# A change to a kernel

A Trainium2 kernel in Tile. Each change is traced through the code before it is run; then its result is given, and at the end why.

## The inputs

From the reference program:

~~~python
D_MODEL = 1024
BATCH = 1
SEQ = 512
DEPTH = 1
FOX_HEADS = 8
FOX_HEAD_DIM = 64
FOX_WIDTH = FOX_HEADS * FOX_HEAD_DIM
DIFF_HEADS = 4
DIFF_QK_DIM = 64
DIFF_V_DIM = 2 * DIFF_QK_DIM
DIFF_WIDTH = DIFF_HEADS * DIFF_V_DIM
BRANCH_WIDTH = 512
N_BRANCHES = 2
BLOCK_Q = 128
ROPE_THETA = 10000.0
NORM_EPS = 1e-6
SUBLN_EPS = 1e-5
SPLIT_SIZES = [
    FOX_WIDTH,
    FOX_WIDTH,
    FOX_WIDTH,
    FOX_HEADS,
    FOX_WIDTH,
    DIFF_HEADS * 2 * DIFF_QK_DIM,
    DIFF_HEADS * 2 * DIFF_QK_DIM,
    DIFF_WIDTH,
    DIFF_WIDTH,
    N_BRANCHES * D_MODEL,
]
N_IN = sum(SPLIT_SIZES)
SPLIT_POINTS = [int(v) for v in np.cumsum(SPLIT_SIZES)[:-1]]
MEM_LEN = 256
A_HEADS = 8
A_HEAD_DIM = 64
A_WIDTH = A_HEADS * A_HEAD_DIM
MOBA_BLOCK = 256
MOBA_TOPK = 3
Q_BLOCK = 128
G_HEADS = 4
G_WIDTH = D_MODEL - A_WIDTH
G_HEAD_V = G_WIDTH // G_HEADS
G_KEY_WIDTH = G_WIDTH // 2
G_HEAD_K = G_KEY_WIDTH // G_HEADS
G_GATE_RANK = 16
G_GATE_NORM = 16.0
G_CHUNK = 64
X_HEADS = 4
def setup_inputs(seed=0):
    out = dict(first_inputs(seed))
    for name, value in second_inputs(seed + 1).items():
        if name != "x":
            out[name + "_2"] = value
    return out
def setup_inputs(seed=0):
    import zlib
    import numpy as np
    out = dict(_drawn_inputs(seed))
    spreads = {}
    factors = {'b_gate_2': 3.925,
     'g_norm_2': 4.151,
     'norm_xattn_2': 8.0,
     'norm_mem_2': 8.0,
     'norm_mlp_2': 6.568}
    for name, (base, spread) in spreads.items():
        noise = np.random.default_rng([zlib.crc32(name.encode()), seed]).standard_normal(out[name].shape)
        drawn = base * np.exp(spread * noise) if base else spread * noise
        out[name] = __import__('jax').numpy.asarray(drawn.astype(out[name].dtype))
    for name, factor in factors.items():
        out[name] = (out[name] * factor).astype(out[name].dtype)
    return out
~~~

## The kernel

This version passes the check below. Parts that the changes do not touch are left out, as marked.

~~~python
import math
from bisect import bisect_right
from contextlib import ExitStack
import numpy as np
import concourse.bass as bass
import concourse.tile as tile
from concourse import mybir
from concourse._compat import with_exitstack
from concourse.masks import make_identity
F32 = mybir.dt.float32
F32R = mybir.dt.float32r
U8 = mybir.dt.uint8
# ... lines 13 to 17 left out
P = 128
T = 512
D = 1024
NT = T // P
BIG = 1e30
HUGE = 3e38
LEVELS = (64, 32, 16, 8, 4, 2, 1)
NWIN = 640
IDLE, LOG, DEPS, WR, STALL = [], [], {}, {}, []
class Event:
    def __init__(self):
        self.at = None
class Pool:
    def __init__(self, pe, pool, bufs):
        self.pe, self.pool, self.bufs, self.rings = pe, pool, bufs, {}
    def __enter__(self):
        self.tiles = self.pool.__enter__()
# ... lines 35 to 39 left out
    def tile(self, shape, dtype, **args):
        z = self.tiles.tile(shape, dtype, **args)
        self.pe.place(z, self.rings.setdefault(args.get("tag", args["name"]), []), args.get("bufs", self.bufs))
        return z
class Weave:
# ... lines 45 to 53 left out
        return Pool(self, self.tc.tile_pool(**args), args["bufs"])
    def place(self, tile, ring, bufs):
        self.catch_up()
        ring.append(ring[-bufs] if len(ring) >= bufs else np.full((2, 4, max(4096, math.prod(tile.shape[1:]))), self.floor))
        self.cells[tile.name] = ring[-1]
        self.fresh[tile.name] = (self.turns.setdefault(id(ring), [0.0]))
    def _cell(self, ap):
# ... lines 61 to 64 left out
        row = ap.ap[0][0] or math.prod(t.shape[1:])
        p0, off = divmod(ap.offset, math.prod(t.shape[1:]))
        q0, q1 = p0 // 32, (p0 + ap.ap[0][1] + 31) // 32
        c = c[:, q0:q1, off:]
        return np.lib.stride_tricks.as_strided(
            c, (2, q1 - q0, *[n for _, n in ap.ap[1:]]), (*c.strides[:2], *[8 * s for s, _ in ap.ap[1:]]))
# ... lines 71 to 92 left out
    def _trace(self, i):
# ... lines 94 to 106 left out
        turns = [self.fresh.pop(a.tensor.name) for a in outs if a.tensor.name in self.fresh]
# ... lines 108 to 144 left out
    def settle(self):
        self.catch_up()
        for z in self.order.values():
            z.sort(key=lambda x: x[:2])
            for (_, _, a), (_, _, b) in zip(z, z[1:]):
# ... lines 150 to 156 left out
    def until(self, *aps):
        self.catch_up()
        return max(0.0, max(self._cell(a)[0].max() for a in aps) + self.IN["PE"] - self.now)
    def free(self, bank):
        return self._cell(bank).max() + self.IN["PE"] if bank is not None else 0.0
    def _chain(self, cost, o, *ins):
        self.catch_up()
        i = self.nc.cur_bb.bb.instructions[-1]
        if self.last is not None:
# ... lines 166 to 179 left out
    def mm(self, o, lhsT, rhs, start, stop):
        self.nc.tensor.matmul(o, lhsT, rhs, start=start, stop=stop)
        n, m = o.free_size(), o.partition_size()
        if rhs.dtype == F32R:
            cost = max(n / 2.4, 53.0)
        else:
            cost = 4 * max(n / 2.4, 27.0)
        self._chain(cost, o, lhsT, rhs)
    def mm3(self, o, lh, ll, rh, rl, start, stop):
        self.mm(o, lh, rh, start, False)
        self.mm(o, lh, rl, False, False)
        self.mm(o, ll, rh, False, stop)
# ... lines 192 to 197 left out
    def run(self):
        while self.streams:
            soonest = None
            for item in list(self.streams):
                gen, at, ev = item
                if ev is not None:
                    if ev.at is None:
                        continue
                    at = ev.at
                if at <= self.now:
# ... lines 208 to 213 left out
                soonest = at if soonest is None else min(soonest, at)
            else:
                assert soonest is not None, "streams wait for each other"
# ... lines 217 to 220 left out
def two_block_kernel(ctx: ExitStack, tc: tile.TileContext, a: dict, out: bass.AP):
# ... lines 222 to 229 left out
    wts = ctx.enter_context(pe.pool(name="wts", bufs=4))
# ... lines 231 to 235 left out
    def bank():
        pe.catch_up()
        i = min((z for z in range(8) if z not in taken.values()), key=lambda z: (pe.free(banks[z]), given[z]))
        z = psum.tile([P, 512], F32, tag=f"b{i}", name=f"b{i}")
        taken[z.name], given[i], banks[i] = i, max(given) + 1, z[:, :]
        return z
    def room(n=1):
        pe.catch_up()
        return max(0.0, sorted(pe.free(banks[z]) for z in range(8) if z not in taken.values())[n - 1] - pe.now)
    def put(z):
        taken.pop(z.name)
# ... lines 247 to 253 left out
    def ev(name):
        return events.setdefault(name, Event())
    def done(name):
        ev(name).at = pe.now + pe.after()
    def split(h, l, src, scale=None):
        hf = h.bitcast(F32)
        if scale is None:
            nc.scalar.copy(h, src)
            nc.vector.tensor_tensor(l, src, hf, op=ALU.subtract)
        else:
            nc.scalar.activation(h, src, AF.Copy, scale=scale)
            nc.vector.scalar_tensor_tensor(l, src, scale, hf, op0=ALU.mult, op1=ALU.subtract)
    def pair(pool, shape, tag, bufs=1):
        h = pool.tile(shape, F32R, tag=tag + "_h", name=tag + "_h", bufs=bufs)
        l = pool.tile(shape, F32R, tag=tag + "_l", name=tag + "_l", bufs=bufs)
# ... lines 269 to 275 left out
    def fetch(pool, src, bufs):
        c = src.shape[1]
        raw = pool.tile([P, src.shape[0] // P * c], F32, tag="raw", name="raw", bufs=bufs)
        nc.sync.dma_start(raw.rearrange("p (k c) -> p k c", c=c), src.rearrange("(k p) c -> p k c", p=P))
        return raw
    def load_w(src):
        k, c = src.shape[0] // P, src.shape[1]
        raw = early.pop(0) if early else fetch(wts, src, 2)
        wh = wts.tile([P, k * c], F32R, tag="wh", name="wh")
        wl = wts.tile([P, k * c], F32R, tag="wl", name="wl")
        split(wh, wl, raw)
        loaded.append(tuple(z.rearrange("p (k c) -> p k c", c=c) for z in (wh, wl)))
    def ahead(n):
        while len(loaded) < n and queue:
            load_w(queue.pop(0))
    def next_w(extra=AHEAD):
        ahead(1 + extra)
        return loaded.pop(0)
    class ProjT:
        def __init__(self, srcT, src, evac, need=(), name=None, n=T):
            self.srcT, self.evac, self.need, self.name, self.n = srcT, evac, need, name, n
            self.kts = src.shape[0] // P
            cw = 1024 // self.kts
            self.blocks = [src[:, c:c + cw] for c in range(0, src.shape[1], cw)]
            self.cw = cw
            queue.extend(self.blocks)
        def part(self, acc, w, c, lo, hi):
            (xh, xl), (wh, wl) = self.srcT, w
            yield pe.until(wh, wl)
# ... lines 305 to 308 left out
        def run(self):
            for e in self.need:
                yield ev(e)
            m = 0
            for _ in self.blocks:
                w = next_w()
                for j in range(self.cw // P):
                    yield room()
                    acc = bank()
                    yield from self.part(acc, w, slice(j * P, j * P + P), 0, self.n)
                    self.evac(m, acc[:, :self.n])
                    put(acc)
                    if self.name:
                        done(self.name if len(self.blocks) * self.cw == P else f"{self.name}{m}")
                    m += 1
    class LateT:
        def __init__(self, jobs, first, last, cut):
            self.jobs, self.events, self.cut, self.held = jobs, (first, last), cut, []
        def first(self):
            for e in self.events[0]:
                yield ev(e)
            for i, j in enumerate(self.jobs):
                yield room()
                w, acc = next_w(min(AHEAD, len(self.jobs) - 1 - i)), bank()
                self.held.append((j, w, acc))
                yield from j.part(acc, w, slice(0, P), 0, self.cut)
        def rest(self):
            for e in self.events[1]:
                yield ev(e)
            for i, (j, w, acc) in enumerate(self.held):
                yield from j.part(acc, w, slice(0, P), self.cut, T)
                j.evac(0, acc)
                put(acc)
# ... lines 342 to 344 left out
    class ProjN:
        def __init__(self, srcT, src, evac, need=(), tiles=None, name=None, nt=NT, depth=2, cut=0, knead=None,
# ... lines 347 to 349 left out
            self.n = src.shape[0] // (2 * P)
# ... lines 351 to 353 left out
        def go(self, i, k, t):
            s = slice(t * P, t * P + P)
# ... lines 356 to 358 left out
        def rows(self, lo, hi):
            for i in range(lo, min(hi, self.flat)):
                if i in self.knead:
                    yield ev(self.knead[i])
                self.ws.append(next_w())
                yield pe.until(*self.ws[-1])
# ... lines 365 to 368 left out
        def first(self):
            for e in self.need:
                yield ev(e)
            yield room(self.nt)
            self.accs = [bank() for _ in range(self.nt)]
            self.ws = []
            yield from self.rows(0, self.cut)
        def rest(self):
            yield from self.rows(self.cut, self.n)
            for t in range(self.nt):
                if self.tiles:
                    yield ev(self.tiles[t])
                for i in range(self.flat, self.n):
                    if t == 0:
                        if i in self.knead:
                            yield ev(self.knead[i])
                        self.ws.append(next_w(min(AHEAD, self.n - 1 - i)))
                        yield pe.until(*self.ws[-1])
# ... lines 387 to 392 left out
                put(self.accs[t])
# ... lines 394 to 405 left out
    def thin(o, w, n, src):
        m = w.shape[2]
        for k in range(8):
            h = lambda: pe.mm(o[:m, :], w[:, k, :], src[0][:, k, :], k == 0, k == 7)
            if k == 0:
                h()
            pe.mm(o[:n, :], w[:, k, :n], src[1][:, k, :], False, False)
# ... lines 413 to 415 left out
    def sumsq(src, junk):
        ss = small.tile([P, 1], F32, tag="ss", name="ss", bufs=12)
        nc.scalar.activation(junk, src, AF.Square, scale=1.0 / 32, accum_out=ss)
        return ss
    def plus_eps(ss):
        nc.gpsimd.tensor_scalar(ss, ss, 1e-6, None, op0=ALU.add)
        return ss
# ... lines 423 to 431 left out
    def gain(pool, ap, bufs=2):
        g = pool.tile([P, D], F32, tag="gain", name="gain", bufs=bufs)
        nc.scalar.dma_start(g, ap.to_broadcast([P, D]))
        return g
    def norm_t(pool, src, g, dst, t, name, parts=None, bufs=2):
        xn = pool.tile([P, D], F32, tag="xn", name="xn", bufs=bufs)
        rs = rstd_of(parts or [sumsq(src, xn)])
        for c in (slice(0, 512), slice(512, D)):
            nc.vector.scalar_tensor_tensor(xn[:, c], src[:, c], rs, g[:, c], op0=ALU.mult, op1=ALU.mult)
        for k0 in range(0, 8, 4):
            yield pe.until(xn[:, k0 * P:(k0 + 4) * P])
            yield room()
            tp = bank()
            s = slice(t * P, t * P + P)
            for k in range(4):
                pe.transpose(tp[:, k * P:k * P + P], xn[:, (k0 + k) * P:(k0 + k + 1) * P], ident)
            split(dst[0][:, k0:k0 + 4, s], dst[1][:, k0:k0 + 4, s], tp.rearrange("p (k s) -> p k s", s=P))
            put(tp)
        done(f"{name}{t}")
    class Att:
# ... lines 452 to 455 left out
        def pts(self, j, i, nj=1, step=1, istep=0, w=P):
            return [bass.AP(z.tensor, z.offset + 384 * j + P * i, [list(z.ap[0]), [384 * step + P * istep, nj], [1, w]])
                    for z in self.ptt]
# ... lines 459 to 465 left out
        def halves(self):
            return [(c, slice(64 * c, 64 * c + 64), slice(64 - 64 * c, 128 - 64 * c)) for c in range(2)]
        def stack_q(self, src, scale):
            q = self.two("q2")
            for c, own, _ in self.halves():
                nc.scalar.activation(q[c][own, :], src[own, :], AF.Copy, scale=scale)
            for c, own, other in self.halves():
                nc.vector.scalar_tensor_tensor(q[c][other, :], src[own, :], scale, q[c][own, :].bitcast(F32),
                                               op0=ALU.mult, op1=ALU.subtract)
            return q
        def stack_k(self, src):
            k, l = self.two("k2"), self.pool.tile([P, T], F32R, tag="kl", name="kl", bufs=2)
            for c, own, _ in self.halves():
# ... lines 479 to 483 left out
        def o(self, tag="o", bufs=2):
            return self.pool.tile([P, T], F32, tag=tag, name=tag, bufs=bufs)
        def gate(self, z):
# ... lines 487 to 489 left out
            nc.vector.scalar_tensor_tensor(zg, th, 1.0, z, op0=ALU.add, op1=ALU.mult)
            return zg
        def probs(self, s, n, window):
# ... lines 493 to 496 left out
            put(s)
# ... lines 498 to 502 left out
        def transposed(self, p, i, b):
            tp = bank()
# ... lines 505 to 507 left out
            if b:
                pts = [bass.AP(z.tensor, z.offset + 2048 - 384 * i, [list(z.ap[0]), [512, i + 1], [1, P]])
                       for z in self.ptt]
            else:
                pts = self.pts(0, i, i + 1)
            split(*pts, tp[:, :(i + 1) * P].rearrange("p (j s) -> p j s", s=P))
            put(tp)
        def scores(self, q, k, c, i):
            n = (i + 1) * P
            s = bank()
            qs, own = slice(i * P, i * P + P), slice(64 * c, 64 * c + 64)
            pe.mm(s[:, :n], q[c][:, qs], k[0][c][:, :n], True, False)
            pe.mm(s[:, :n], q[c][own, qs], k[1][own, :n], False, True)
            return s, n
        def values64(self, v, h, u, b):
            part = slice(64 * (h % 2), 64 * (h % 2) + 64)
            av = bank()
            vv = [z.rearrange("p (h c) -> p h c", c=P)[:, h, :] for z in v]
            for j in range(NT):
                c = slice(j * P, T)
                ph, pl = self.row(j, b)
                if j == 0:
                    pe.mm(av, vv[0], ph, True, False)
                pe.mm(av[:64, c], vv[j][:, :64], pl, False, False)
                if j > 0:
                    pe.mm(av[:, c], vv[j], ph, False, j == NT - 1)
# ... lines 534 to 536 left out
            nc.vector.tensor_tensor(u[part, :], av[:64, :], lo[:64, :], op=ALU.add)
            put(av)
        def values128(self, v, h, b):
            av = bank()
            for j in range(NT):
                c = slice(j * P, T)
                e = slice(h * P, h * P + P)
                pe.mm3(av[:, c], v[0][:, j, e], v[1][:, j, e], *self.row(j, b), j == 0, j == NT - 1)
# ... lines 545 to 547 left out
            put(av)
            return o
        def log_sigmoid(self, zs, shape):
            nas = [self.wk("na")[:shape[0], :shape[1]] for _ in zs]
            for z, na in zip(zs, nas):
                nc.vector.scalar_tensor_tensor(na, z, -1.0, z, op0=ALU.mult, op1=ALU.min)
# ... lines 554 to 558 left out
        def head_norms(self, os, gsc, zgs, dst, k0, eps, name):
            mss, lns = [], []
            for o in os:
                sq = self.wk("sq")
                nc.scalar.activation(sq, o, AF.Square)
                sh, sl = self.wk("sqh", F32R), self.wk("sql", F32R)
                split(sh, sl, sq)
                yield pe.until(sh, sl)
                yield room()
                ms = bank()
                pe.mm(ms, ones, sh, True, False)
                pe.mm(ms, ones, sl, False, True)
                mss.append(ms)
            for ms in mss:
                lns.append(self.wk("ln"))
                nc.scalar.activation(lns[-1], ms, AF.Ln, bias=eps)
                put(ms)
            for h, (o, ln, zg) in enumerate(zip(os, lns, zgs)):
                nc.scalar.activation(ln, ln, AF.Exp, scale=-0.5)
                nc.vector.scalar_tensor_tensor(o, o, gsc, ln, op0=ALU.mult, op1=ALU.mult)
                nc.vector.tensor_tensor(o, o, zg, op=ALU.mult)
                split(dst[0][:, k0 + h, :], dst[1][:, k0 + h, :], o)
# ... lines 581 to 585 left out
    def attention(free, units, ahead_of, behind):
        pend, nxt, out, b = [], 0, None, None
        def finish():
            o, at, b, _ = out
            yield max(0.0, at - pe.now)
            for e in o.get("vneed", ()):
                yield ev(e)
            yield room()
            yield from o["out"](b) or ()
        for i, u in enumerate(units):
            while nxt < len(units) and nxt <= i + ahead_of:
                w = units[nxt]
                if nxt > i and any(ev(e).at is None or ev(e).at > pe.now for e in w["need"]):
                    break
                for e in w["need"]:
                    yield ev(e)
                yield room()
                pend.append(w["scores"]())
                nxt += 1
                yield 0
            if out is not None and (i - out[3] > behind or "out" in u):
# ... lines 607 to 609 left out
            st = pend.pop(0)
            yield pe.until(st)
            if b is None:
                while not [z for z in free if z or "keep0" not in u or ev(u["keep0"]).at]:
# ... lines 614 to 616 left out
            yield room()
# ... lines 618 to 622 left out
    def v64_evac(v):
        def f(t, acc):
            vv = v[t].rearrange("p (h c) -> p h c", c=P)
            split(vv[:, :, :64], vv[:, :, 64:], acc.rearrange("p (h c) -> p h c", c=64))
        return f
    def v128_evac(v):
        return lambda t, acc: split(v[0][:, t, :], v[1][:, t, :], acc)
# ... lines 630 to 645 left out
    with pe.pool(name="n1", bufs=2) as n1:
        xts = []
        vb = ProjN(hT, w_in[:, 3080:3592], v128_evac(v3), tiles=[f"h1_{t}" for t in range(NT)], name="vb", depth=4)
        for t in range(NT):
# ... lines 650 to 654 left out
            early.append(fetch(n1, queue[t], NT))
        warm = n1.tile([P, 1], F32, name="warm")
        nc.scalar.activation(warm, mhalf, AF.Square)
        wake = bank()
        for i in range(WAKE):
            pe.transpose(wake[:, i % 4 * P:i % 4 * P + P], ident, ident)
        put(wake)
        def first_norms():
            for t in range(NT):
# ... lines 664 to 667 left out
    vt = vpool.tile([P, NT, 1024], F32R, tag="v", name="v")
    v4 = [vt[:, t, :] for t in range(NT)]
    with pe.pool(name="a1", bufs=1) as a1:
        att = Att(a1, 4, 3, 4)
# ... lines 672 to 679 left out
        split(wfs[:, :, :8], wfs[:, :, 32:], wf)
        bf = a1.tile([8, 1], F32, name="bf")
        nc.scalar.dma_start(bf, a["b_forget"].rearrange("o h -> h o"))
        def forget():
            fs = bank()
# ... lines 685 to 688 left out
            put(fs)
# ... lines 690 to 693 left out
            nc.vector.tensor_tensor_scan(c8, one8, cs, 0.0, op0=ALU.mult, op1=ALU.add)
            nc.gpsimd.dma_start(crow, c8)
            done("crow")
        rc = a1.tile([P, T], F32, tag="wn", name="rc", bufs=2)
        nc.scalar.dma_start(rc, a["c_cos"])
        rsn = a1.tile([P, T], F32, tag="wn", name="rsn", bufs=2)
        nc.scalar.dma_start(rsn, a["c_sin"])
        lv = []
        for nm in ("lambda_q1", "lambda_k1", "lambda_q2", "lambda_k2"):
            lt = att.wk(nm)[:, :64]
            nc.scalar.dma_start(lt, a[nm].to_broadcast([P, 64]))
            lv.append(lt)
        les, sc = [], a1.tile([P, 5], F32, name="scalars")
        for i in range(2):
            ld = sc[:, i:i + 1]
            nc.vector.scalar_tensor_tensor(lv[2 * i], lv[2 * i], 1.0, lv[2 * i + 1], op0=ALU.mult, op1=ALU.mult,
# ... lines 710 to 718 left out
        nc.vector.tensor_scalar(gs, gs, 0.5 * (1.0 - lam_init), None, op0=ALU.mult)
        eps5 = sc[:, 4:5]
        nc.vector.memset(eps5, 1e-5)
        def rope_evac(store, scale=None):
            def f(n, acc):
# ... lines 724 to 727 left out
                nc.vector.tensor_tensor(raw, raw, rc, op=ALU.mult)
                nc.gpsimd.tensor_tensor(sw, sw, rsn, op=ALU.mult)
# ... lines 730 to 732 left out
        def bias_rows():
# ... lines 734 to 736 left out
            split(th, tl, tab)
            yield ev("dk0")
            for c, n in ((slice(0, 512), 2), (slice(512, NWIN), 8)):
# ... lines 740 to 746 left out
                yield pe.until(hot, far)
                yield room()
                s = bank()
                pe.mm(s[:8, :w], th, hot, True, False)
                pe.mm(s[:8, :w], tl, hot, False, True)
                nc.vector.tensor_tensor(far, s[:8, :w], far, op=ALU.add)
                put(s)
                for h in range(0, 8, n):
                    nc.gpsimd.dma_start(rows[h:h + n, :, c], far[h:h + n].unsqueeze(1).to_broadcast([n, P, w]))
# ... lines 756 to 777 left out
        def b_evac(b, m0):
            def f(n, acc):
                t = th[b, m0 + n]
                nc.vector.scalar_tensor_tensor(t, t, 1.0, acc, op0=ALU.add, op1=ALU.mult)
                if b == 0:
                    nc.gpsimd.tensor_tensor(t, t, th[1, m0 + n], op=ALU.add)
                    split(mT[0][:, m0 + n, :], mT[1][:, m0 + n, :], t, 0.5)
# ... lines 785 to 787 left out
        def branch(b, c, need=()):
            return [ProjT(sub(mixT, 4 * b, 4), w_branch[b][:, 256 * c:256 * c + 256], b_evac(b, 2 * c), need,
                          name=f"br{b}{c}_")]
# ... lines 791 to 794 left out
        def fox_unit(h, i, us={}, wns={}):
            t = h // 2
            u = {"need": [f"q{t}", f"k{t}", "crow"], "n": 128 * (i + 1), "keep0": "diff3"}
            last = slice(i * P, i * P + P)
            def scores():
                if i == NT - 1:
                    for g in ([0, 1] if h == 0 else [h + 1] if h < 7 else []):
                        wns[g] = a1.tile([P, T], F32, tag="wn", name="wn", bufs=2)
                        nc.gpsimd.dma_start(wns[g], crow[g:g + 1, :].to_broadcast([P, T]))
# ... lines 804 to 808 left out
                nc.vector.tensor_scalar(p[:, :n], p[:, :n], r, None, op0=ALU.mult)
                return p
            def out(b):
# ... lines 812 to 814 left out
                if h % 2:
                    z = us[t]
                    nc.vector.tensor_tensor(z, z, zgs[t], op=ALU.mult)
                    split(mixT[0][:, t, :], mixT[1][:, t, :], z, 0.5)
# ... lines 819 to 823 left out
        def diff_unit(h, i, os=[]):
            u = {"need": [f"dq{h}", f"dk{h}"], "n": 128 * (i + 1) + 300}
            def scores():
# ... lines 827 to 830 left out
                if i == NT - 1:
                    done(f"diffs{h}")
                (p1, r1), (p2, r2) = pr
                nc.vector.tensor_scalar(p2[:, :n], p2[:, :n], r2, lam, op0=ALU.mult, op1=ALU.mult)
                nc.vector.scalar_tensor_tensor(p1[:, :n], p1[:, :n], r1, p2[:, :n], op0=ALU.mult, op1=ALU.subtract)
# ... lines 836 to 842 left out
            if i == NT - 1:
# ... lines 844 to 846 left out
        pe.add(attention(att.free, [diff_unit(h, i) for h in range(4) for i in range(NT)], 1, 1))
        pe.add(attention(att.free, [fox_unit(h, i) for h in range(8) for i in reversed(range(NT))], 2, 1))
        pe.add(stream(jobs))
        pe.run()
    with pe.pool(name="m1", bufs=1) as m1:
# ... lines 852 to 854 left out
        ys = [m1.tile([P, D], F32, tag="y", name="y", bufs=4) for _ in range(NT)]
        xts, yss = {}, {}
        def y_norm(t, y):
            rs, ss = rstd_of(yss[t]), []
            for c in (slice(0, 512), slice(512, D)):
                nc.vector.scalar_tensor_tensor(y[:, c], y[:, c], rs, xts[t][:, c], op0=ALU.mult, op1=ALU.add)
                ss.append(sumsq(y[:, c], xts[t][:, c]))
            plus_eps(ss[0])
            yield from norm_t(m1, y, gn, hT, t, "h2_", ss)
        def y_evac(c):
            def f(t, acc):
                s = slice(512 * c, 512 * c + 512)
                ss = sumsq(acc, ys[t][:, s])
                nc.vector.tensor_tensor(ys[t][:, s], acc, gp[:, s], op=ALU.mult)
                yss.setdefault(t, []).append(ss if c else plus_eps(ss))
# ... lines 870 to 874 left out
        jobs = []
        for c in range(4):
            jobs += (gates(c, 1) + branch(1, c) if c > 1 else []) + (gates(c, 0) if c else []) + branch(0, c)
        for c in range(2):
            jobs.append(ProjN(mT, w_out[:, 512 * c:512 * c + 512], y_evac(c), knead={3: "br03_1"}, depth=4 * c))
        def gqk(t):
            return [ProjT(hT, cols2(1536, t), None, name=f"qg{t}"), ProjT(hT, cols2(1792, t), None, name=f"kg{t}")]
        gqks = gqk(0) + gqk(1)
        h2 = [f"h2_{t}" for t in range(NT)]
        late = LateT(gqks[:LATE2], h2[:2], h2[2:], 2 * P)
        pe.add(stream(jobs + [Do(late.first)]))
        pe.run()
        for t in range(NT):
            nc.sync.dma_start(x1[t * P:t * P + P, :], ys[t])
    tgs.close()
    with pe.pool(name="a2", bufs=1) as a2:
        att = Att(a2, 6, 3, 2)
        gn2 = a2.tile([P, 1], F32, name="gn2")
        nc.gpsimd.dma_start(gn2, a["g_norm_2"].rearrange("o e -> e o"))
        nc.vector.tensor_scalar(gn2, gn2, 0.5, None, op0=ALU.mult)
        eps6 = a2.tile([P, 1], F32, name="eps6")
        nc.vector.memset(eps6, 1e-6)
        msk = a2.tile([P, 9 * 64], U8, name="msk")
        for i in range(2):
            mraw = att.wk("mraw")[:, :288]
            nc.gpsimd.dma_start(mraw, a["c_lvl"][:, 288 * i:288 * i + 288])
            nc.vector.tensor_copy(msk[:, 288 * i:288 * i + 288], mraw)
        wg = att.wk("wg")[:, :P].rearrange("p (k c) -> p k c", c=16)
        nc.gpsimd.dma_start(wg, w_in2[:, 2560:2576].rearrange("(k p) c -> p k c", p=P))
        wgs = a2.tile([P, 8, 32], F32R, tag="wn", name="wgs", bufs=2)
        split(wgs[:, :, :16], wgs[:, :, 16:], wg)
        wu = att.wk("wu")[:32, :256]
        for i in range(2):
            nc.gpsimd.dma_start(wu[16 * i:16 * i + 16, :], a["w_gate_up_2"][0])
        ws = a2.tile([P, 2, 256], F32R, tag="wn", name="wus", bufs=2)
        wuh, wul = ws[:32, 0], ws[:32, 1]
        split(wuh, wul, wu)
        bg = a2.tile([P, 2], F32, name="bg")
        nc.gpsimd.dma_start(bg, a["b_gate_2"][0].rearrange("(t p) -> p t", p=P))
        qg, kg, bc, tots, tot2s, zgs = [], [], [], [], [], []
        def decays():
            keep = att.wk("keep")
            nc.vector.memset(keep, 1.0)
            nc.vector.memset(keep.rearrange("p (a b) -> p a b", b=P)[:, :, 0:1], 0.0)
            yield ev("h2_3")
            gl = bank()
            yield from thin(gl, wgs, 16, hT)
            glh, gll = att.wk("glh", F32R)[:32, :], att.wk("gll", F32R)[:32, :]
            split(glh, gll, gl[:32, :])
            put(gl)
            yield pe.until(glh, gll)
            zs = []
            for t in range(2):
                s = bank()
                c = slice(t * P, t * P + P)
                pe.mm3(s, wuh[:, c], wul[:, c], glh, gll, True, True)
                z = att.wk("za")
                nc.vector.tensor_scalar(z, s, bg[:, t:t + 1], None, op0=ALU.add)
                put(s)
                zs.append(z)
                yield 0
            att.log_sigmoid(zs, (P, T))
            for t in range(2):
                b = a2.tile([P, T], F32, name=f"bc{t}")
                nc.vector.tensor_tensor_scan(b, keep, zs[t], 0.0, op0=ALU.mult, op1=ALU.add)
                bc.append(b)
                tot = a2.tile([P, NT + 1], F32, name=f"tot{t}")
                nc.vector.tensor_scalar(tot[:, :NT], b.rearrange("p (b c) -> p b c", c=P)[:, :, P - 1], 1.0 / 16, None, op0=ALU.mult)
                tot2 = tot[:, NT:]
                nc.vector.tensor_tensor(tot2, tot[:, 0:1], tot[:, 1:2], op=ALU.add)
                tots.append(tot)
                tot2s.append(tot2)
                done(f"b{t}")
        both = {}
        def gl_evac(store, tag, t, scale):
            def f(n, acc):
                if t == 0:
                    both[tag] = att.two(tag, F32)
                z = both[tag][t]
                nc.scalar.activation(z, acc, AF.Copy, scale=scale)
# ... lines 955 to 980 stand in the diff
            split(*kqs, kq)
            yield pe.until(*[z[:, :] for z in kqs])
            for h in range(2):
                yield room()
# ... lines 985 to 1008 stand in the diff
                pend = [level(t, LEVELS[0])]
                yield from selves(t)
# ... lines 1011 to 1020 stand in the diff
            e1, e2 = att.wk("e1"), att.wk("e2")
            for i in range(NT):
                c = slice(i * P, i * P + P)
                if i % 2:
                    nc.scalar.activation(e1[:, c], b[:, c], AF.Exp, scale=1.0 / 16)
                else:
                    nc.scalar.activation(e1[:, c], b[:, c], AF.Exp, scale=-1.0 / 16, bias=tots[t][:, i:i + 1])
            r1, rq, rk = [z.rearrange("p (m u s) -> p m u s", u=2, s=P) for z in (e1, q, k)]
            nc.vector.tensor_tensor(r1[:, :, 1, :], r1[:, :, 1, :], rq[:, :, 1, :], op=ALU.mult)
            nc.gpsimd.tensor_tensor(r1[:, :, 0, :], r1[:, :, 0, :], rk[:, :, 0, :], op=ALU.mult)
            nc.scalar.activation(e2[:, 0:P], b[:, 0:P], AF.Exp, scale=-1.0 / 16, bias=tot2s[t])
            nc.scalar.activation(e2[:, P:2 * P], b[:, P:2 * P], AF.Exp, scale=-1.0 / 16, bias=tots[t][:, 1:2])
            nc.scalar.activation(e2[:, 2 * P:3 * P], b[:, 2 * P:3 * P], AF.Exp, scale=1.0 / 16)
            nc.scalar.activation(e2[:, 3 * P:], b[:, 3 * P:], AF.Exp, scale=1.0 / 16, bias=tots[t][:, 2:3])
            nc.gpsimd.tensor_tensor(e2[:, :2 * P], e2[:, :2 * P], k[:, :2 * P], op=ALU.mult)
            nc.vector.tensor_tensor(e2[:, 2 * P:], e2[:, 2 * P:], q[:, 2 * P:], op=ALU.mult)
            done(f"gla{t}")
            return e1, e2
        def gla_out():
            yield ev("levels")
            es = [across(t) for t in range(2)]
            os = []
            for h in range(4):
                t = h // 2
                e1, e2 = es[t]
                yield ev(f"gla{t}")
                while 0 not in att.free:
                    yield 300.0
                att.free.remove(0)
                part = slice(64 * (h % 2), 64 * (h % 2) + 64)
                yield room(2)
                s1, s2 = bank(), bank()
                for i in (0, 2):
# ... lines 1054 to 1060 stand in the diff
                put(s2)
                yield pe.after()
                yield ev("vg")
                yield room()
                os.append(att.values128(v3, h, 0))
                done(f"go{h}")
                yield 0
                if h % 2:
                    yield ev(f"rg{t}_1")
                    yield from att.head_norms(os[h - 1:], gn2, zgs[h - 1:h + 1], mixT, 3 + h, eps6, f"gn{t}")
        qs, ks = [], []
        def moba_unit(h, i, us={}, wns={}):
            t = h // 2
            u = {"need": [f"mq{t}", f"mk{t}"] + ["rows"] * (h + i == 0), "n": 128 * (i + 1)}
            part = slice(64 * (h % 2), 64 * (h % 2) + 64)
            def scores():
                if i == 0:
                    for g in ([0, 1] if h == 0 else [h + 1] if h < 7 else []):
                        wns[g] = a2.tile([P, T], F32, tag="wn", name="wn", bufs=2)
                        nc.gpsimd.dma_start(wns[g], bass.AP(rows.tensor, rows.offset + g * P * NWIN + 127,
                                                            [[NWIN - 1, P], [1, T]]))
                s, n = att.scores(qs[t], ks[t], h % 2, i)
                if h % 2 and i == NT - 1:
                    done(f"mobas{t}")
                p, r = att.probs(s, n, wns[h][:, T - n:])
                nc.vector.tensor_scalar(p[:, :n], p[:, :n], r, None, op0=ALU.mult)
                return p
            def out(b):
                if h % 2 == 0:
                    us[t] = att.o("mo", 1)
                att.values64(v4, h, us[t], b)
                if h % 2:
                    split(mixT[0][:, t, :], mixT[1][:, t, :], us[t])
                    done(f"moba{t}")
                    done(f"mo{t}")
            u["scores"], u["turn"] = scores, lambda p, b: att.transposed(p, i, b)
            if i == 0:
                u["keep0"] = "go3"
            if i == NT - 1:
                u["out"], u["vneed"] = out, ["mva"] + ["go3"] * (h == 1)
            return u
        def mq(t):
            need = ["gla1"] if t == 1 else [f"mobas{t - 2}"] if t > 1 else []
            return [ProjT(hT, cols2(0, t), att.q_evac(qs, -0.125), need, f"mq{t}"),
                    ProjT(hT, cols2(512, t), att.k_evac(ks), need, f"mk{t}")]
        for t in range(2):
            gqks[2 * t].evac = gl_evac(qg, "q2", t, 0.125)
            gqks[2 * t + 1].evac = gl_evac(kg, "k2", t, 1.0)
        def rg(t):
            return [ProjT(hT, cols2(2576, 2 * t, 2), lambda n, acc: zgs.append(att.gate(acc)), ["gn0"] * t, name=f"rg{t}_")]
        jobs = [Do(late.rest)] + gqks[LATE2:] + [Do(decays), ProjN(hT, w_in2[:, 2048:2560], v128_evac(v3), name="vg")] + mq(0) + rg(0) + mq(1)
        jobs += [ProjN(hT, w_in2[:, 1024:1536], v64_evac(v4), name="mva")]
        jobs += rg(1) + mq(2) + mq(3)
        out2 = [ProjN(mixT, w_out2[:, 512 * c:512 * c + 512], None, cut=0 if c else 3, depth=4 * c, kts=[4, 6, 0, 2],
                      need=["gn0", "gn1"]) for c in range(2)]
        out2[0].knead = {2: "mo1", 3: "mo3"}
        jobs.append(Do(out2[0].first))
        pe.add(attention(att.free, [moba_unit(h, i) for h in range(8) for i in range(NT)], 2, 1))
        pe.add(gla_out())
        pe.add(gla_scores())
        pe.add(stream(jobs))
        pe.run()
    vps.close()
    xres = ctx.enter_context(pe.pool(name="xres", bufs=1)).tile([P, NT, D], F32, name="xres")
    nc.gpsimd.dma_start(xres, x1.rearrange("(t p) d -> p t d", p=P))
    def add_res(pool, g, name, bufs=2):
        parts = {}
        def evac(c):
            def f(t, acc):
                y = xres[:, t, 512 * c:512 * c + 512]
                nc.vector.tensor_tensor(y, acc, y, op=ALU.add)
                ss = sumsq(y, acc)
                parts.setdefault(t, []).append(ss if c else plus_eps(ss))
                if c == 1:
                    pe.add(norm_t(pool, xres[:, t, :], g, hT, t, name, parts[t], bufs), True)
            return f
        return evac
    with ExitStack() as xa:
        x2 = xa.enter_context(pe.pool(name="x2", bufs=1))
        kx = pair(x2, [P, 8, 256], "kx")
        vx = pair(x2, [P, 2, D], "vx")
        with pe.pool(name="x2n", bufs=1) as x2n:
# ... lines 1143 to 1150 left out
            def vx_evac(c):
                def f(t, acc):
                    s = slice(512 * c, 512 * c + 512)
                    split(vx[0][:, t, s], vx[1][:, t, s], acc)
# ... lines 1155 to 1159 left out
            jobs.append(ProjT(memT, w_xkv[:, :D], lambda n, acc: split(kx[0][:, n, :], kx[1][:, n, :], acc),
# ... lines 1161 to 1166 left out
        qx, pts = {}, {}
        free = [0, 1]
        def q_evac(h):
            def f(n, acc):
                if n == 0:
                    qx[h] = pair(x2, [P, 2, T], "qx", bufs=2)
                split(qx[h][0][:, n, :], qx[h][1][:, n, :], acc, 1.0 / 16)
            return f
        def cross_unit(h, i):
            u = {"need": [f"qx{h}_1"] + [f"h3_{t}" for t in range(4)], "n": 256}
            qi = slice(i * P, i * P + P)
            def scores():
                q = qx[h]
                s = bank()
# ... lines 1181 to 1183 left out
                if i == NT - 1:
# ... lines 1185 to 1190 left out
                put(s)
                r = small.tile([P, 1], F32, tag="r", name="r")
                nc.vector.reciprocal(r, sm)
                nc.vector.tensor_scalar(p, p, r, None, op0=ALU.mult)
                return p
            def turn(p, b):
                if i == 0:
                    pts[h] = pair(x2, [P, 2, T], "ptx", bufs=2)
                pt = pts[h]
                tp = bank()
                for j in range(2):
                    pe.transpose(tp[:, j * P:j * P + P], p[:, j * P:j * P + P], ident)
                split(pt[0][:, :, qi], pt[1][:, :, qi], tp[:, :256].rearrange("p (j s) -> p j s", s=P))
                put(tp)
            def out(b):
                pt = pts[h]
                free.append(b)
                for d in range(2):
                    av = bank()
                    c = slice(256 * h + d * P, 256 * h + d * P + P)
                    for j in range(2):
                        pe.mm3(av, vx[0][:, j, c], vx[1][:, j, c], pt[0][:, j, :], pt[1][:, j, :], j == 0, j == 1)
                    split(mixT[0][:, 2 * h + d, :], mixT[1][:, 2 * h + d, :], av)
                    put(av)
                    if d == 0:
                        yield room()
# ... lines 1217 to 1219 left out
            if i == NT - 1:
                u["out"] = out
            return u
        jobs = [ProjT(hT, w_xq[:, 256 * h:256 * h + 256], q_evac(h),
                      [f"h3_{t}" for t in range(4)] + ([f"cxs{h - 2}"] if h > 1 else []), f"qx{h}_") for h in range(4)]
# ... lines 1225 to 1228 left out
        pe.add(attention(free, [cross_unit(h, i) for h in range(4) for i in range(NT)], 2, 1))
        def u_evac(m):
            def f(n, acc):
                r = relu[m % 2]
                nc.scalar.activation(r, acc, AF.Relu)
                nc.vector.tensor_tensor(r, acc, r, op=ALU.mult)
                split(uT[0][:, m, :], uT[1][:, m, :], r)
# ... lines 1236 to 1238 left out
        def up(m, s=0):
            return ProjT(hT, w_up[:, 2048 * s + P * m:2048 * s + P * m + P], u_evac(m), need=[] if s else h4,
                         name=f"u{s}_{m}")
# ... lines 1242 to 1244 left out
    with pe.pool(name="f2", bufs=1) as f2:
# ... lines 1246 to 1249 left out
        def d_evac(s, c):
            def f(t, acc):
# ... lines 1252 to 1255 left out
                ss = sumsq(y, acc)
                fin.setdefault(t, []).append(ss if c else plus_eps(ss))
                if c == 1:
                    rs = rstd_of(fin[t])
                    for q in range(2):
                        e = slice(512 * q, 512 * q + 512)
                        o = f2.tile([P, T], F32, tag="o", name="o", bufs=3)
                        nc.vector.scalar_tensor_tensor(o, xres[:, t, e], rs, gf[:, e], op0=ALU.mult, op1=ALU.mult)
# ... lines 1264 to 1274 left out
def _constants():
# ... lines 1276 to 1291 left out
    lvl = [((i > j) & ((i ^ j) >= w) & ((i ^ j) < 2 * w))[:, np.arange(P) & w > 0] for w in LEVELS] + [i == j]
# ... lines 1293 to 1298 left out
def kernel(**inputs):
# ... lines 1300 to 1303 left out
    for name, v in [(n, inputs[n]) for n in _INS] + list(_constants().items()):
        v = np.ascontiguousarray(v)
        arrays[f"in_{name}"] = v
        aps[name] = nc.dram_tensor(f"in_{name}", v.shape, mybir.dt.from_np(v.dtype), kind="ExternalInput").ap()
# ... lines 1308 to 1312 left out
~~~

## The check

Each version is built for the chip and then run in the instruction-level simulator with its race detector on. The run must end, and the outputs must be finite and agree with the reference within bounds. A version can fail by a data race, a semaphore race, a deadlock, NaN or inf, wrong values, a read of memory that it has not written, or a refusal by the build. The simulator fills memory that was never written with NaN and refuses most reads of bytes that still belong to an earlier tile. Tile gives a tile its slot at its first write; tiles of one tag take their slots in the order in which the code first writes them, while other ready work may be reordered; a deadlock over slots is found when the kernel is built.

## Change 1, to the kernel above

~~~diff
--- before.py
+++ after.py
@@ -955,26 +955,17 @@
                 store.append(z)
             return f
         ats = []
-        def put_scores(s, t, h, l=None):
-            w = LEVELS[l] if l is not None else 1
-            at = ats[t][:, T * h:T * h + T]
-            if l is None:
-                at, m, s = [z.rearrange("p (g c) -> p g c", c=P) for z in (at, msk[:, 448:], s)]
-            else:
-                at = at.rearrange("p (g m u s) -> p g m u s", g=NT, u=2, s=w)[:, :, :, 1, :]
-                m, s = [z.rearrange("p (g m s) -> p g m s", m=64 // w, s=w) for z in (msk[:, 64 * l:64 * l + 64], s[:, :256])]
-            nc.vector.copy_predicated(at, m.to_broadcast(list(s.shape)), s)
-        def blocks(t, l, dd):
-            w, ss = LEVELS[l], [bank() for _ in range(2)]
-            d4 = dd.rearrange("p (b m u s) -> p b m u s", b=NT, u=2, s=w)[:, :, :, 1, :]
-            for b in range(NT):
-                for h in range(2):
-                    part = slice(64 * h, 64 * h + 64)
-                    pe.mm(ss[h][:, 64 * b:64 * b + 64].rearrange("p (m s) -> p m s", s=w),
-                          dd[part, b * P:b * P + P], d4[part, b], True, True)
+        def blocks(t, l, keys, queries):
+            w, s = LEVELS[l], bank()
+            for i in range(NT):
+                c = slice(i * P, i * P + P)
+                pe.mm(s[:, c], keys[:, c], queries[:, c], True, True)
             for h in range(2):
-                put_scores(ss[h], t, h, l)
-                put(ss[h])
+                at = ats[2 * t + h].rearrange("p (g m u s) -> p g m u s", g=NT, u=2, s=w)[:, :, :, 1, :]
+                m = msk[:, 64 * l:64 * l + 64].rearrange("p (g m s) -> p g m s", g=1, s=w)
+                sh = s.rearrange("p (g h m s) -> p g h m s", g=NT, h=2, s=w)[:, :, h]
+                nc.vector.copy_predicated(at, m.to_broadcast(list(sh.shape)), sh)
+            put(s)
         def selves(t):
             kq, kqs = att.wk("kq"), [att.wk("kqs", F32R) for _ in range(2)]
             nc.vector.scalar_tensor_tensor(kq, kg[t], 128.0, qg[t], op0=ALU.mult, op1=ALU.mult)
@@ -985,24 +976,37 @@
                 part, s = slice(64 * h, 64 * h + 64), bank()
                 pe.mm(s, ones[part, :], kqs[0][part, :], True, False)
                 pe.mm(s, ones[part, :], kqs[1][part, :], False, True)
-                put_scores(s, t, h)
+                nc.vector.copy_predicated(ats[2 * t + h].rearrange("p (b c) -> p b c", c=P),
+                                          msk[:, 448:].rearrange("p (b c) -> p b c", b=1).to_broadcast([P, NT, P]),
+                                          s.rearrange("p (b c) -> p b c", c=P))
                 put(s)
         def level(t, w):
             q, k, b = qg[t], kg[t], bc[t]
             dd = att.wk("dd")
             b3, d3 = [z.rearrange("p (m s) -> p m s", s=2 * w) for z in (b, dd)]
-            q4, k4, d4 = [z.rearrange("p (m u s) -> p m u s", u=2, s=w) for z in (q, k, dd)]
+            k4, d4 = [z.rearrange("p (m u s) -> p m u s", u=2, s=w) for z in (k, dd)]
             nc.vector.tensor_tensor(d3, b3, b3[:, :, w - 1:w].to_broadcast([P, T // (2 * w), 2 * w]), op=ALU.subtract)
             nc.scalar.activation(d4[:, :, 1, :], d4[:, :, 1, :], AF.Exp, scale=1.0 / 16)
             nc.scalar.activation(d4[:, :, 0, :], d4[:, :, 0, :], AF.Exp, scale=-1.0 / 16)
-            nc.vector.tensor_tensor(d4[:, :, 1, :], q4[:, :, 1, :], d4[:, :, 1, :], op=ALU.mult)
+            holes.append(holes.pop(0))
+            z = holes[0]
+            for h in range(2):
+                r = slice(64 * h, 64 * h + 64)
+                zh = z.rearrange("p (g h m s) -> p g h m s", g=NT, h=2, s=w)[r, :, h]
+                q5, d5 = [y.rearrange("p (g m u s) -> p g m u s", g=NT, u=2, s=w)[r, :, :, 1, :] for y in (q, dd)]
+                nc.vector.tensor_tensor(zh, q5, d5, op=ALU.mult)
             nc.gpsimd.tensor_tensor(d4[:, :, 0, :], k4[:, :, 0, :], d4[:, :, 0, :], op=ALU.mult)
-            return dd
+            return dd, z
+        holes = []
         def gla_scores():
-            for t in range(2):
-                at = a2.tile([P, 2 * T], F32, tag="at", name="at", bufs=2)
+            for h in range(4):
+                at = a2.tile([P, T], F32, tag="at", name="at", bufs=4)
                 nc.gpsimd.memset(at, 0.0)
                 ats.append(at)
+            yield ev("b1")
+            for _ in range(2):
+                holes.append(att.o())
+                nc.gpsimd.memset(holes[-1], 0.0)
             for t in range(2):
                 for e in (f"qg{t}", f"kg{t}", f"b{t}"):
                     yield ev(e)
@@ -1011,10 +1015,10 @@
                 for l in range(len(LEVELS)):
                     if l + 1 < len(LEVELS):
                         pend.append(level(t, LEVELS[l + 1]))
-                    dd = pend.pop(0)
-                    yield pe.until(dd[:, :])
-                    yield room(2)
-                    blocks(t, l, dd)
+                    keys, queries = pend.pop(0)
+                    yield pe.until(keys[:, :], queries[:, :])
+                    yield room()
+                    blocks(t, l, keys, queries)
             done("levels")
         def across(t):
             q, k, b = qg[t], kg[t], bc[t]
@@ -1054,7 +1058,7 @@
                     pe.mm(s1[:, i * P:i * P + P], e1[part, i * P:i * P + P], e1[part, (i + 1) * P:(i + 2) * P], True, True)
                 for i in range(2):
                     pe.mm(s2[:, i * 256:i * 256 + 256], e2[part, i * P:i * P + P], e2[part, 2 * P:], True, True)
-                split(*att.pts(0, 0, NT, 1, 1), ats[t][:, T * (h % 2):T * (h % 2) + T].rearrange("p (b c) -> p b c", c=P))
+                split(*att.pts(0, 0, NT, 1, 1), ats[h].rearrange("p (b c) -> p b c", c=P))
                 split(*att.pts(0, 1, 2, 2, 2), s1.rearrange("p (b u c) -> p b u c", u=2, c=P)[:, :, 0, :])
                 split(*att.pts(0, 2, 2, 1, 0, 256), s2.rearrange("p (b c) -> p b c", c=256))
                 put(s1)
~~~

### Trace

1. The diff, in order.
   - `put_scores` goes. `blocks` takes `keys, queries`, uses one bank in place of two, and runs four 128x128 matmuls in place of eight with K=64.
   - `selves` writes `ats[2 * t + h]` through an inlined copy.
   - `level` no longer multiplies q into `dd`. It writes q times the decay into a tile from `holes` and returns both.
   - `gla_scores` makes four `at` tiles [P,T] in place of two [P,2T], waits on `b1`, and takes two `att.o()` tiles (tag "o", bufs 2), zeroed on GpSimd.
   - The loop unpacks pairs and asks for `room()` in place of `room(2)`.
   - `gla_out` reads `ats[h]`.

2. Layout of the padded queries. `zh = z.rearrange("p (g h m s) -> p g h m s", g=NT, h=2, s=w)[r, :, h]`. With 512 columns, m*w = 64. Head h owns columns 128g+64h to 128g+64h+63, on partitions 64h to 64h+63.
   - w=64: m=1. w=8: m=8. w=1: m=64. The column set is the same at each level, because (m s) is one contiguous run of 64.
   - Could a later level leave stale values in the zero part? The complement (rows of head 0 with columns of head 1, and the reverse) is never written after the memset, and the written part is rewritten whole at each level. The zeros hold for all 14 calls.

3. Shapes of the multiply. `q5` and `d5` come from "p (g m u s)" with g=4, u=2, s=w, so m = 64/w, and index u=1 gives [64, 4, m, w], the shape of `zh`. At w=64 that is [64,4,1,64]; at w=2, [64,4,32,2]; at w=1, [64,4,64,1].
   - There are at most three free dims, and the vector skill page gives the tensor_tensor layout three 3-D patterns. In `q5`, g and m also merge, since 64/w * 2w = 128.
   - Both SBUF inputs and the output start at partition 0 or 64 together. The Trainium skill's page on VectorE warns of a hang when two SBUF inputs start in different quadrants; these start in the same one.

4. The matmul. `pe.mm(s[:, c], keys[:, c], queries[:, c], True, True)` with c of 128 columns gives out[j, 64h+n] = the sum over 128 partitions of keys[p,j] * queries[p, 64h+n]. Only the rows of head h have nonzero queries in those columns, so this is the old K=64 product plus zeros.
   - 0 times inf would be NaN, so are the keys finite? Columns u=0 hold k * exp(-(b - b_mid)/16), columns u=1 now hold exp((b - b_mid)/16) without q. The scan of log sigmoids falls along a block, and `keep` resets it every 128 columns. A group of 2w is at most 128, so it lies within one block. Both exponents are at most 0, and the values are finite.

5. Key columns with u=1 are no longer q*exp. Are the resulting output rows used? The mask is `(i > j) & ((i ^ j) >= w) & ((i ^ j) < 2 * w)`: the highest differing bit is w, and i>j, so j has that bit clear. Rows with u=1 are never copied, and their changed content is dropped.

6. The masked copy. `sh` = s[:, g, h, m, s] picks column 128g+64h+m*w+s, and `at` gets 128g+2w*m+w+s of head h. The removed code took 64g+m*w+s of `ss[h]` to the same place.
   - Example, w=2, h=1, g=3, m=5, s=1: source 384+64+10+1 = 459, target 384+20+2+1 = 407. Within the block, 23 = 4*5+2+1 is the column numbered 11 of those with bit 2 set, and 459-448 = 11. It agrees.
   - The mask slice of 64 columns becomes [P,1,m,w] and broadcasts to [P,4,m,w]. In `selves`, `msk[:, 448:]` is 576-448 = 128 columns, so [P,1,128] broadcasts to [P,4,128] as before.

7. PSUM. Four matmuls share one bank, each with start and stop. The PSUM page says a start clears the written bits of the whole bank but not its data; each of these is a group of one, so nothing later accumulates onto a cleared part. Four times 128 fp32 columns is 2 KiB, one bank. Both copies come before `put(s)`, and one `bank()` matches `room()`. Tile orders the DVE reads after the PE writes.

8. Rotation of `holes`. `holes.append(holes.pop(0)); z = holes[0]` alternates.
   - Start [A,B]. level(0,64) uses B. In the loop with l=0, level(0,32) uses A, then blocks reads B. With l=1, level(0,16) writes B, after that read in the code, so Tile adds the WAR wait.
   - At l=6 no new level is made. Seven calls end on B; level(1,64) then takes A, last read by blocks at l=5. The last call of t=1 uses A. At no point does a pending pair share its tile with a newer write.
   - `holes = []` stands after `level` in the text but before any call, so the closure finds it.

9. Slots of tag "o". The printed user of `self.o` in this pool besides "mo" (its own tag) appears to be `values128`, whose allocation is in left-out lines 545 to 547. `gla_out` begins with `yield ev("levels")`, and `done("levels")` follows the last `blocks`. So the next "o" tiles are made after the last accesses to both holes in the code, and they wait only on those reads.
   - Could another unseen user (`gate`, the `lo` of `values64`) take tag "o" while the holes live? Those lines are left out, and nothing printed shows it.

10. First writes. Each hole is fully memset on GpSimd in SBUF before `level` writes its parts; each `at` is memset whole, as the skipped triangle needs. `dd` is written whole by the subtract. No byte is read unwritten.

11. Does `yield ev("b1")` close a circle? `decays` sets b1 after "h2_3" and its own banks, and nothing in it waits for `gla_scores`. The projections before it in `jobs` do not either. `mq(1)` waits on "gla1", but it stands after `Do(decays)`. The stream reaches b1 first, so no circle forms.

12. Space: four `at` of 2 KiB equal two of 4 KiB. The "o" tag keeps its two buffers and its shape. Index: `ats[2t+h]` covers 0..3, and `gla_out` takes `ats[h]` with t = h//2, the same head.

13. Weighing. Layout, masks, zeros, bank use and rotation agree by numbers. The riskiest new access is the PE read of the full 128 rows of `queries`, closed by `nc.gpsimd.memset(holes[-1], 0.0)` and by the fixed column set of `zh`. The remaining doubt is an unseen user of the "o" slots. The forecast is that the version passes.

Verdict before the run: it passes the check (chance of passing: 88 in 100).

### Result

The version passed the check.

## Why change 1 passed

A near version deadlocked:

~~~text
DeadlockException: Deadlock detected!
Tile wn_4833 (needed by I-4834, InstDMACopy from kernel.py::1084) is waiting for a slot of tag 'wn' (without tag= or offset=, a tile's tag is its name) of pool 'a2' (bufs=2); all of that tag's slots are held by hole_4471, hole_4473.
Tile raw_5235 (needed by I-5236, InstDMACopy from kernel.py::279) is waiting for a slot of tag 'raw' (without tag= or offset=, a tile's tag is its name) of pool 'wts' (bufs=2); all of that tag's slots are held by raw_5068, raw_5162.
If the tiles on a line above must be live at the same time, raise bufs= for their tag or give some of them another tag.
[cut]
~~~

From that version to this one:

~~~diff
--- before.py
+++ after.py
@@ -1006,5 +1006,5 @@
             yield ev("b1")
             for _ in range(2):
-                holes.append(a2.tile([P, T], F32, tag="wn", name="hole", bufs=2))
+                holes.append(att.o())
                 nc.gpsimd.memset(holes[-1], 0.0)
             for t in range(2):
~~~

Which slots the two long-lived `holes` tiles occupy is where this could most easily have broken. They are used from `yield ev("b1")` until the last `blocks`. Meanwhile `moba_unit` at h=0, i=0 may already ask for `wns[0]` and `wns[1]`: its need is only `mq0`, `mk0` and `rows`, none of which waits for `levels`. Those two tiles use tag "wn", bufs 2.

The near version put the holes on that tag, and its message says so: `wn_4833`, needed by an `InstDMACopy`, waits for slots "held by hole_4471, hole_4473". The cycle's remaining edges are not printed. Likely that DMA, issued on `nc.gpsimd`, stands ahead of later `level` multiplies on GpSimd, which the holes' last readers need. The stuck `raw_5235` is likely a consequence.

`holes.append(att.o())` moves them to tag "o", bufs 2. MoBA's output uses `att.o("mo", 1)`, another tag. The other visible candidate, `values128`, runs in `gla_out` after `yield ev("levels")`, so it asks only once the last `blocks` is emitted. The deciding rule comes from the message: a tile waits while all slots of its tag are held.

The arithmetic holds because the column set of `zh` is the same at every w, so the zeros from the memset survive.

On a chip. No chip run of this version is shown, and a pass in the simulator leaves that open.

The trace in hindsight. Step 9 decided it: tag "o" has no printed user before `levels` is done. Recounted: column 459 goes to 407, mask index 11; seven calls per t end on B, then on A; four tiles of 2 KiB equal two of 4 KiB.

Step 9 rested on left-out lines for `values128`, `gate` and `lo`, as it said; the pass settles that no unseen user of "o" blocks the build. Step 11 traced only the events around `b1`. It did not name the MoBA window tiles, whose overlap with the levels makes the choice of tag decisive; step 9's check of "o" covers this version without them.

To carry over. When a change keeps new tiles live across a long loop in a pool shared by interleaved streams, list every user of the chosen tag and check whether one can ask for a slot before the loop's last read.
